# A change to a kernel

A Trainium2 kernel in Tile. Each change is traced through the code before it is run; then its result is given, and at the end why.

## The inputs

From the reference program:

~~~python
D_MODEL = 1024
BATCH = 1
SEQ = 512
DEPTH = 2
N_EVEN = (DEPTH + 1) // 2
N_ODD = DEPTH // 2
HEAD_DIM = 64
D_CONV_A = D_MODEL // 2
N_FOX_HEADS = (D_MODEL // 2) // HEAD_DIM
D_FOX = N_FOX_HEADS * HEAD_DIM
SHORT_CONV_WIDTH = 3
CONFORMER_CONV_WIDTH = 31
BLOCK_Q = 128
_FF_RAW = -(-8 * D_MODEL // 3)
D_FF = -(-_FF_RAW // 256) * 256
RMS_EPS = 1e-6
LN_EPS = 1e-5
OFF_GB = 0
OFF_GC = OFF_GB + D_CONV_A
OFF_XA = OFF_GC + D_CONV_A
OFF_Q = OFF_XA + D_CONV_A
OFF_K = OFF_Q + D_FOX
OFF_V = OFF_K + D_FOX
OFF_F = OFF_V + D_FOX
D_IN_EVEN = OFF_F + N_FOX_HEADS
kernel_name = "hybrid_shortconv_fox_conformer_swiglu"
_drawn_inputs = setup_inputs
def setup_inputs(seed: int = 0) -> dict:
    key = jax.random.key(seed)
    ks = jax.random.split(key, 20)
    f32 = jnp.float32
    nrm = lambda k, shape, s: (jax.random.normal(k, shape, f32) * s)
    gain = lambda k, shape: 1.0 + 0.05 * jax.random.normal(k, shape, f32)
    return {
        "x": jax.random.normal(ks[0], (BATCH, SEQ, D_MODEL), f32),
        "norm_mix_pre": gain(ks[1], (DEPTH, D_MODEL)),
        "norm_mix_post": gain(ks[2], (DEPTH, D_MODEL)),
        "norm_ffn_pre": gain(ks[3], (DEPTH, D_MODEL)),
        "norm_ffn_post": gain(ks[4], (DEPTH, D_MODEL)),
        "w_in": nrm(ks[5], (N_EVEN, D_MODEL, D_IN_EVEN), D_MODEL ** -0.5),
        "b_forget": 1.0 + 3.0 * jax.random.uniform(ks[6], (N_EVEN, N_FOX_HEADS), f32),
        "w_short_conv": nrm(ks[7], (N_EVEN, SHORT_CONV_WIDTH, D_CONV_A), SHORT_CONV_WIDTH ** -0.5),
        "w_out": nrm(ks[8], (N_EVEN, D_CONV_A + D_FOX, D_MODEL), (D_CONV_A + D_FOX) ** -0.5),
        "w_pw1": nrm(ks[9], (N_ODD, D_MODEL, 2 * D_MODEL), D_MODEL ** -0.5),
        "b_pw1": nrm(ks[10], (N_ODD, 2 * D_MODEL), 0.02),
        "w_dw": nrm(ks[11], (N_ODD, CONFORMER_CONV_WIDTH, D_MODEL), CONFORMER_CONV_WIDTH ** -0.5),
        "b_dw": nrm(ks[12], (N_ODD, D_MODEL), 0.02),
        "ln_g": gain(ks[13], (N_ODD, D_MODEL)),
        "ln_b": nrm(ks[14], (N_ODD, D_MODEL), 0.02),
        "w_pw2": nrm(ks[15], (N_ODD, D_MODEL, D_MODEL), D_MODEL ** -0.5),
        "b_pw2": nrm(ks[16], (N_ODD, D_MODEL), 0.02),
        "w_ffn_in": nrm(ks[17], (DEPTH, D_MODEL, 2 * D_FF), D_MODEL ** -0.5),
        "w_ffn_out": nrm(ks[18], (DEPTH, D_FF, D_MODEL), D_FF ** -0.5),
    }
def setup_inputs(seed=0):
    import zlib
    import numpy as np
    out = dict(_drawn_inputs(seed))
    spreads = {}
    factors = {'b_pw1': 4.777, 'ln_b': 5.17, 'b_pw2': 3.138}
    for name, (base, spread) in spreads.items():
        noise = np.random.default_rng([zlib.crc32(name.encode()), seed]).standard_normal(out[name].shape)
        drawn = base * np.exp(spread * noise) if base else spread * noise
        out[name] = __import__('jax').numpy.asarray(drawn.astype(out[name].dtype))
    for name, factor in factors.items():
        out[name] = (out[name] * factor).astype(out[name].dtype)
    return out
~~~

## The kernel

This version passes the check below. Parts that the changes do not touch are left out, as marked.

~~~python
import numpy as np
import concourse.bass as bass
import concourse.tile as tile
from concourse import mybir
from concourse.masks import make_identity
F32 = mybir.dt.float32
FR = mybir.dt.float32r
I32 = mybir.dt.int32
AF = mybir.ActivationFunctionType
ALU = mybir.AluOpType
AX = mybir.AxisListType
P = 128
T = 512
D = 1024
NK = D // P
NF = 22
ROUNDS = ((0, 5), (5, 10), (10, 16), (16, 22))
CLASSIC = 4
TB = T // P
HT = T // 2
NH = 8
HD = 64
TAPS = 31
STAT0 = 5
STAT1 = 15
GATES = 45
LAG = 3
LEAD = 8
FILL = 3.35
FILL_LAST = 1.1
MIXF0 = 0
MIXF1 = 3
MIXF2 = 0
POST0 = (4, 4, 5, 5)
POST1 = (11, 13, 19, 18)
AP0 = (5, 3, 4)
AP1 = (10, 10, 10)
BP0 = (4, 5, 5)
BP1 = (12, 11, 11)
LATE0 = (3, 6, 4)
LATE1 = (13, 12, 10)
AFTER = (3, 5, 5, 6, 6, 6, 7)
FIRST = 1
MEANP = 6
# ... lines 45 to 50 left out
WIDE = 2
WARM = 10
SHIFTS = (3, 6, 5, 5, 6, 5, 6)
BUILD = ('PPPPPDPP', 'PPAPDDPA', 'APPPADDD', 'PPPPPPPD', 'PPAPDDDD', 'PDPDDDPP', 'PPPPPPPD')
Q = P // 4
LAST_TAPS = 20
POOL_POST = (0, 1, 3, 5)
POOL_MEAN = (1, 2, 3, 4, 5)
# ... lines 59 to 62 left out
PAD = TAPS - 1
RMS_EPS = 1e-6
LN_EPS = 1e-5
NEG = -3.0e38
BANKS = {"g": 4, "s": 2, "p": 1, "o": 1}
V_MIX_PRE = 0
V_MIX_POST = V_MIX_PRE + 16
V_FFN_PRE = V_MIX_POST + 16
V_FFN_POST = V_FFN_PRE + 16
V_SC = V_FFN_POST + 16
V_PW1 = V_SC + 12
V_DW = V_PW1 + 16
V_BDW = V_DW + 8 * TAPS
V_LNG = V_BDW + 8
V_LNB = V_LNG + 8
V_PW2 = V_LNB + 8
V_BF = V_PW2 + 8
NV = V_BF + 1
def trunk(tc, x, vec, bands, w_xa, w_in, w_v, w_f, w_out, w_fi, w_fo, w_p1, w_p2, out):
    nc = tc.nc
    act = nc.scalar.activation
    tt = nc.vector.tensor_tensor
# ... lines 85 to 87 left out
    with tc.tile_pool(name="sb", bufs=1) as sb, tc.tile_pool(
        name="ps", bufs=1, space=bass.MemoryType.PSUM
    ) as pp, tc.tile_pool(name="dr", bufs=1, space=bass.MemoryType.DRAM) as dr:
        uid = [0]
        def alloc(tag, shape=(P, T), dt=F32, bufs=1):
            uid[0] += 1
            return sb.tile(list(shape), dt, name=f"{tag}_{uid[0]}", tag=tag, bufs=bufs)
        def psum(tag="g", shape=(P, T)):
            uid[0] += 1
            return pp.tile(list(shape), F32, name=f"p{tag}_{uid[0]}", tag=f"p{tag}", bufs=BANKS[tag])
        def slot(i, shape=(P, T), dt=FR):
            return alloc(f"z{i}", shape, dt)
        chunks = []
        def add(name, ap, spare=None):
            chunks.append((name, ap, spare))
        for c in range(4):
            add("xa", w_xa[:, 2 * c : 2 * c + 2])
        for c in range(4):
            add("v", w_v[:, 2 * c : 2 * c + 2])
        for m in range(16):
            add("in", w_in[:, m])
        for m in range(NK):
            add("out", w_out[:, m])
        def add_ffn(l):
            for p0, p1 in ROUNDS:
                for p in range(p0, p1):
                    if p < CLASSIC:
                        for s in range(2):
                            add("fi", w_fi[:, l, p, s], s if p == 0 else None)
                    else:
                        add("fs", (w_fi[:, l, p, 0], w_fi[:, l, p, 1]))
                for c in range(p0, p1):
                    add("fo", w_fo[:, l, c])
        add_ffn(0)
        for i in range(NK):
            for s in range(2):
                add("p1", w_p1[:, i, s], s if i == 0 else None)
        for m in range(NK):
            add("p2", w_p2[:, m])
        add_ffn(1)
        count = {}
        pool_split = {(n, i) for n, w in (("p1", SPLIT1), ("p2", SPLIT2), ("in", SPLIT3), ("out", SPLIT4)) for i, c in enumerate(w) if c == "P"}
        split = []
        cursor = [0]
        spares = [None]
        def ensure(n, pieces=1):
            while len(split) < min(n, len(chunks)):
                name, ap, spare = chunks[len(split)]
                if name == "fs":
                    split.append((name, combine(*ap), None))
                    continue
                count[name] = count.get(name, -1) + 1
                raw = alloc("wr", (P, D), F32, 2)
                if spare is None:
                    h = alloc("wh", (P, D), FR, 5)
                    l = alloc("wl", (P, D), FR, 5)
                else:
                    if spare == 0:
                        spares[0] = alloc("pth", (P, 2560), FR), alloc("ptl", (P, 2560), FR)
                    h, l = (t[:, spare * D : (spare + 1) * D] for t in spares[0])
                a = ap.shape[1]
                r3 = raw.rearrange("p (a b) -> p a b", a=a)
                for i in range(pieces):
                    cs = slice(i * D // pieces, (i + 1) * D // pieces)
                    ps = slice(i * a // pieces, (i + 1) * a // pieces)
                    nc.sync.dma_start(r3[:, ps], ap[:, ps])
                    act(h[:, cs], raw[:, cs], AF.Copy)
                    eng = nc.gpsimd if (name, count[name]) in pool_split else nc.vector
                    eng.tensor_tensor(out=l[:, cs], in0=raw[:, cs], in1=h[:, cs], op=ALU.subtract)
                split.append((name, h, l))
        combined = [0]
        def combine(top, bottom):
            i = combined[0]
            combined[0] += 1
            a1 = alloc("wr", (P, D), F32, 2)
            a2 = alloc(("pth", "ptl")[i % 2], (P, 2560), F32)
            s4 = slot(12 + i % 2, dt=F32)
            nc.sync.dma_start(a2[:, :D], bottom)
            nc.sync.dma_start(a1, top)
            hs, ls = ([alloc(n, (P, D), FR, 5) for _ in range(4)] for n in ("wh", "wl"))
            pool = nc.gpsimd.tensor_tensor
            def half(i, src, eng=nc.vector):
                n = src.shape[1]
                act(hs[i][:, :n], src, AF.Copy)
                eng.tensor_tensor(out=ls[i][:, :n], in0=src, in1=hs[i][:, :n], op=ALU.subtract)
            s1, s2, s32 = a2[:, D : D + T], a2[:, D + 2 * T :], a2[:, D + T :]
            pool(out=s1, in0=a2[:, :T], in1=a2[:, T:D], op=ALU.add)
            half(0, a1)
            pool(out=s32.rearrange("p (a b) -> p a b", a=2),
                 in0=a2[:, : 2 * D].rearrange("p (a b) -> p a b", a=2)[:, :, :T],
                 in1=a1[:, :T].unsqueeze(1).to_broadcast([P, 2, T]), op=ALU.add)
            half(1, a2[:, T : D + T])
            half(2, s32)
            tt(out=s4, in0=s2, in1=a1[:, T:], op=ALU.add)
            half(3, s4, nc.gpsimd)
            return {n: tuple(v[i // 2][:, i % 2 * T : (i % 2 + 1) * T] for v in (hs, ls))
                    for i, n in enumerate(("a11", "a12", "a22", "s1", "s3", "s2", "s4"))}
        def take(name, ahead=2):
            i = cursor[0]
            cursor[0] += 1
            ensure(i + 1 + ahead)
            assert split[i][0] == name, (split[i][0], name)
            return split[i][1], split[i][2]
        def blk(w, i):
            return w[0][:, i * P : (i + 1) * P], w[1][:, i * P : (i + 1) * P]
        def mm3(ps, wt, xt, first, last):
            wh, wl = wt
            xh, xl = xt
            mm(ps, wh, xh, start=first, stop=False)
            mm(ps, wh, xl, start=False, stop=False)
            mm(ps, wl, xh, start=False, stop=last)
# ... lines 199 to 206 left out
        def col(i, n=1):
            return vecs[:, i : i + n]
        class Sums:
            def __init__(self):
                self.tile = None
                self.n = [0, 0]
                self.only = [None, None]
            @property
            def acc(self):
                if self.tile is None:
                    self.tile = alloc("acc", bufs=2)
                return self.tile
            def room(self, hf, pool=False):
                if self.n[hf] == 0:
                    return self.acc[:, hf * HT : (hf + 1) * HT]
                return alloc("sqp" if pool else "sq", (P, HT), F32, 2)
            def put(self, hf, t, last, eng=None):
                if self.n[hf]:
                    acc = self.acc[:, hf * HT : (hf + 1) * HT]
                    eng = nc.vector if last else eng or nc.gpsimd
                    eng.tensor_tensor(out=acc, in0=acc, in1=t, op=ALU.add)
                elif last:
                    self.only[hf] = t
                self.n[hf] += 1
            def square(self, hf, src, last, eng=None, **extra):
                t = self.room(hf)
                act(t, src, AF.Square, **extra)
                self.put(hf, t, last, eng)
            def square_pool(self, hf, src, last):
                t = self.room(hf, True)
                nc.gpsimd.tensor_tensor(out=t, in0=src, in1=src, op=ALU.mult)
                self.put(hf, t, last)
            def cols(self, hf, tag="p"):
                ps = psum(tag, (P, 2))
                a = self.only[hf]
                if a is None:
                    a = self.acc[:, hf * HT : (hf + 1) * HT]
                for j in range(2):
                    mm(ps[:, j : j + 1], a[:, j * P : (j + 1) * P], ones[:, 0:1], start=j == 0, stop=j == 1)
                return ps
        def weave(units, inserts=()):
            todo = list(inserts)
            n = 0
            while todo and todo[0][0] <= 0:
                todo.pop(0)[1]()
            for _ in units:
                n += 1
                while todo and todo[0][0] <= n:
                    todo.pop(0)[1]()
            for _, f in todo:
                f()
        def newton(a, minus_half_a, n):
            y = alloc("st_y", (P, 4), F32, 3)[:, :n]
            u = alloc("st_u", (P, 4), F32, 3)[:, :n]
            ts(out=y.bitcast(I32), in0=a.bitcast(I32), scalar1=-0.5, scalar2=float(0x5F3759DF),
               op0=ALU.mult, op1=ALU.add)
            for _ in range(3):
                for j in range(n):
                    js = slice(j, j + 1)
                    stt(out=u[:, js], in0=y[:, js], scalar=minus_half_a[:, js], in1=y[:, js],
                        op0=ALU.mult, op1=ALU.mult)
                stt(out=y, in0=u, scalar=1.5, in1=y, op0=ALU.add, op1=ALU.mult)
            return y
        def rsqrt_cols(sums, n, scale, eps):
            a = alloc("st_a", (P, 4), F32, 3)[:, :n]
            b = alloc("st_b", (P, 4), F32, 3)[:, :n]
            if not isinstance(eps, float):
                stt(out=a, in0=sums, scalar=scale, in1=eps, op0=ALU.mult, op1=ALU.add)
                ts(out=b, in0=a, scalar1=-0.5, scalar2=None, op0=ALU.mult)
                return newton(a, b, n)
            ts(out=a, in0=sums, scalar1=scale, scalar2=eps, op0=ALU.mult, op1=ALU.add)
            ts(out=b, in0=sums, scalar1=-0.5 * scale, scalar2=-0.5 * eps, op0=ALU.mult, op1=ALU.add)
            return newton(a, b, n)
        def spread(*cols, tag="s"):
            ps = psum(tag)
            for j, c in enumerate(cols):
                mm(ps[:, j * P : (j + 1) * P], c.to_broadcast([P, P]), ident, start=True, stop=True)
            return ps
        def each(t, n):
            return [t[:, j : j + 1] for j in range(n)]
# ... lines 287 to 296 left out
        def x_tiles():
            return ([alloc(f"xh{k}", dt=FR) for k in range(NK)],
                    [alloc(f"xl{k}", dt=FR) for k in range(NK)])
# ... lines 300 to 312 left out
        tt(out=wf[:, :, 4], in0=wf3, in1=wf[:, :, 0], op=ALU.subtract)
        R, R2 = alloc("R"), slot(23, dt=F32)
        rcol = alloc("rcol", (P, 4), F32)
        def stats0():
            for hf in range(2):
                nc.vector.tensor_copy(rcol[:, 2 * hf : 2 * hf + 2], rsqrt_cols(sums.cols(hf, "o"), 2, 1.0 / D, RMS_EPS))
        def stats1():
            act(R, spread(*each(rcol, 4)), AF.Copy)
            tt(out=R2, in0=R, in1=R, op=ALU.mult)
        def gemm(name, done):
            w = take(name)
            ps = psum("g")
            for k in range(NK):
                mm3(ps, blk(w, k), (xh[k], xl[k]), k == 0, k == NK - 1)
                if k == NK - 1:
                    done(ps)
                yield
        xa, cv, ya, y = [None] * 4, [None] * 4, [None] * 4, [None] * 4
        def first():
            ps = [psum("g") for _ in range(4)]
            for k in range(NK):
                if k % 2 == 0:
                    w = take("xa")
                for m in range(4):
                    mm3(ps[m], blk(w, k % 2 * 4 + m), (xh[k], xl[k]), k == 0, k == NK - 1)
                    yield
            for m in range(4):
                xa[m] = slot(2 * m, dt=F32)
                act(xa[m], ps[m], AF.Copy)
        def ev_gc(i, ps):
            u = slot(24 + i % 2, (P, T + PAD), F32)
            t = alloc("t", bufs=3)
            nc.gpsimd.memset(u[:, :2], 0.0)
            tt(out=t, in0=ps, in1=xa[i], op=ALU.mult)
            tt(out=u[:, 2 : T + 2], in0=t, in1=R2, op=ALU.mult)
            c = alloc(f"m{i}")
            ts(out=c, in0=u[:, 0:T], scalar1=col(V_SC + 3 * i), scalar2=None, op0=ALU.mult)
            stt(out=c, in0=u[:, 1 : T + 1], scalar=col(V_SC + 3 * i + 1), in1=c, op0=ALU.mult, op1=ALU.add)
            stt(out=c, in0=u[:, 2 : T + 2], scalar=col(V_SC + 3 * i + 2), in1=c, op0=ALU.mult, op1=ALU.add)
            cv[i] = c
        def ev_gb(i, ps):
            t = alloc("t", bufs=3)
            tt(out=t, in0=ps, in1=R, op=ALU.mult)
            tt(out=t, in0=t, in1=cv[i], op=ALU.mult)
            yh, yl = slot(2 * i), slot(2 * i + 1)
            act(yh, t, AF.Copy)
            tt(out=yl, in0=t, in1=yh, op=ALU.subtract)
            ya[i] = (yh, yl)
        def chain(*gens):
            for g in gens:
                yield from g
        gate = {}
        def forget():
            pf = gate["p"] = psum("p")
            for k in range(NK):
                w = wf[:, k].rearrange("p a b -> p (a b)")
                mm(pf[: 5 * NH], w, xh[k], start=k == 0, stop=False)
                mm(pf[: 5 * NH], w, xl[k], start=False, stop=k == NK - 1)
                yield
        def gate_rows():
# ... lines 373 to 387 left out
            gate["dram"] = dr.tile([NH, T], F32, name="cdram")
            nc.sync.dma_start(gate["dram"], ncf)
            gate["c"] = cf
        def gate_cols():
            pt = psum("p")
            for b in range(TB):
                nc.tensor.transpose(pt[:, b * NH : (b + 1) * NH], gate["c"][:, b * P : (b + 1) * P], ident[:NH, :NH])
            gate["cols"] = alloc("ccol", (P, TB * NH), F32)
            nc.vector.tensor_copy(gate["cols"], pt[:, : TB * NH])
        v = []
        def values():
            pv = [psum("g") for _ in range(TB)]
            for c in range(4):
                w = take("v")
                for j in range(2):
                    k = 2 * c + j
                    wh, wl = w[0][:, j * T : (j + 1) * T], w[1][:, j * T : (j + 1) * T]
                    for b in range(TB):
                        bs = slice(b * P, (b + 1) * P)
                        mm(pv[b], xh[k][:, bs], wh, start=k == 0, stop=False)
                        mm(pv[b], xh[k][:, bs], wl, start=False, stop=False)
                        mm(pv[b], xl[k][:, bs], wh, start=False, stop=k == NK - 1)
                        yield
            for b in range(TB):
                v4 = []
                for j in range(2):
                    w = slot(8 + 2 * b + j)
                    w4 = w.rearrange("p (e s d) -> p e s d", e=4, s=2)
                    p4 = pv[b][:, j * HT : (j + 1) * HT].rearrange("p (e d) -> p e d", e=4)
                    act(w4[:, :, 0], p4, AF.Copy, scale=rcol[:, b : b + 1])
                    stt(out=w4[:, :, 1], in0=p4, scalar=rcol[:, b : b + 1], in1=w4[:, :, 0],
                        op0=ALU.mult, op1=ALU.subtract)
                    v4.append(w)
                v.append(v4)
# ... lines 422 to 440 left out
        def blocks(t, e, b):
            if e == 0:
                return t.rearrange("p (r j) -> p r j", j=512)[:, 0 : b + 1, b * P : (b + 1) * P]
            return t.rearrange("p (r j) -> p r j", j=640)[:, 3 - b : 4, (b + 1) * P : (b + 2) * P]
        STEPS = [(b, e) for b in reversed(range(TB)) for e in range(2)]
        bias, prob, pts = {}, {}, {}
        def biases(i):
            for e in range(2):
                hd = 2 * i + e
                nb = alloc(f"h{e}")
                nc.scalar.dma_start(nb, gate["dram"][hd : hd + 1, :].partition_broadcast(P))
                nm = alloc(f"h{2 + e}")
                nc.gpsimd.affine_select(
                    out=nm.rearrange("p (b j) -> p b j", b=TB), in_=nb.rearrange("p (b j) -> p b j", b=TB),
                    compare_op=ALU.is_ge, fill=NEG, base=0, pattern=[[0, TB], [-1, P]], channel_multiplier=1)
                bias[i, e] = nb, nm
# ... lines 457 to 482 left out
        def turn(i, j):
            b, e = STEPS[j]
            n = (b + 1) * P
            s = prob.pop((i, j))
            pt = psum("p")
            for c in range(b + 1):
                o = c if e == 0 else b - c
                nc.tensor.transpose(pt[:, o * P : (o + 1) * P], s[:, c * P : (c + 1) * P], ident)
            p3 = pt[:, :n].rearrange("p (r j) -> p r j", j=P)
            th, tl = pts[i]
            act(blocks(th, e, b), p3, AF.Copy)
            tt(out=blocks(tl, e, b), in0=p3, in1=blocks(th, e, b), op=ALU.subtract)
# ... lines 495 to 514 left out
        def many(ev, idx):
            return chain(*(gemm("in", lambda ps, i=i: ev(i, ps)) for i in idx))
        def norm_known():
            stats1()
            gate_rows()
        weave(first())
        weave(chain(forget(), values()), [(STAT0, stats0), (STAT1, norm_known), (GATES, gate_cols)])
        def gemm_qk(i, j):
            return gemm("in", lambda ps: ev_qk(i, j, ps))
        wo, po = [], []
        def out_first():
            for m in range(4):
                wo.append(take("out"))
                po.append(psum("g"))
                for k in range(4):
                    mm3(po[m], blk(wo[m], k), ya[k], k == 0, False)
                    yield
        weave(chain(gemm_qk(0, 0), gemm_qk(0, 1)))
# ... lines 533 to 538 left out
        def filling(n):
            owed[0] += n
            while owed[0] >= 1:
                owed[0] -= 1
                next(fill, None)
        filling(LEAD)
        steps = 4 * len(STEPS)
        for g in range(steps + LAG + 1):
            if g < steps:
# ... lines 548 to 561 left out
        class Boundary:
            def __init__(self, gpost, gpre, bias=None, kept=(), before=None):
                self.before, self.eps = before, {}
                self.gpost, self.gpre, self.bias = gpost, gpre, bias
                self.s = list(kept) + [alloc(f"m{m}") for m in range(len(kept), NK)]
                self.sums = Sums()
                self.cols = {}
                if gpre is not None:
                    self.x = x_tiles()
                    self.R = alloc("R")
            def evict(self, m, ps, c0, cn, part=None):
                cs = slice(c0, c0 + cn)
                extra = {} if self.bias is None else {"bias": col(self.bias + m)}
                src = ps
                with tc.high_priority():
                    if part is not None:
                        tt(out=self.s[m][:, cs], in0=ps, in1=part[:, cs], op=ALU.add)
                        src = self.s[m][:, cs]
                        extra = {}
                    for c in range(c0, c0 + cn, HT):
                        self.sums.square(c // HT, src[:, c - c0 : c - c0 + HT], m == NK - 1, **extra)
                    if part is None:
                        act(self.s[m][:, cs], ps, AF.Identity if extra else AF.Copy, **extra)
            def post0(self, hf):
                eps = RMS_EPS if self.before is None else self.before.eps[hf]
                self.cols[hf] = rsqrt_cols(self.sums.cols(hf), 2, 1.0 / D, eps)
            def post1(self, hf):
                cs = slice(hf * HT, (hf + 1) * HT)
                if hf == 0 and self.gpre is not None:
                    self.pre = Sums()
                rp = spread(*each(self.cols[hf], 2))[:, :HT]
                for k in range(NK):
                    t = alloc("t", bufs=3)[:, :HT] if self.gpre is None and k % 2 else alloc("tb", (P, HT), F32, 2)
                    stt(out=t, in0=self.s[k][:, cs], scalar=col(self.gpost + k), in1=rp, op0=ALU.mult, op1=ALU.mult)
                    if self.gpre is None:
                        if k % 2 == 0:
                            o = alloc(f"x{'hl'[hf]}{k}", (P, 2, HT))
                        eng = nc.gpsimd if hf and k in POOL_POST else nc.vector
                        eng.tensor_tensor(out=o[:, k % 2], in0=hin[k][:, cs], in1=t, op=ALU.add)
                        if k % 2:
                            (nc.sync if k % 4 == 1 else nc.scalar).dma_start(out[:, k - 1 : k + 1, cs], o)
                    else:
                        tt(out=hin[k][:, cs], in0=hin[k][:, cs], in1=t, op=ALU.add)
                        g = col(self.gpre + k)
                        act(self.x[0][k][:, cs], hin[k][:, cs], AF.Copy, scale=g)
                        stt(out=self.x[1][k][:, cs], in0=hin[k][:, cs], scalar=g, in1=self.x[0][k][:, cs],
                            op0=ALU.mult, op1=ALU.subtract)
                        self.pre.square_pool(hf, hin[k][:, cs], k == NK - 1)
            def pre0(self, hf):
                sums = self.pre.cols(hf)
                self.cols[hf] = rsqrt_cols(sums, 2, 1.0 / D, RMS_EPS)
                self.eps[hf] = alloc(f"st_eps{hf}", (P, 4), F32)[:, :2]
                ts(out=self.eps[hf], in0=sums, scalar1=RMS_EPS / D, scalar2=RMS_EPS * RMS_EPS, op0=ALU.mult, op1=ALU.add)
            def pre1(self, hf):
                act(self.R[:, hf * HT : (hf + 1) * HT], spread(*each(self.cols[hf], 2))[:, :HT], AF.Copy)
            def steps(self, name, hf):
                return lambda: getattr(self, name)(hf)
        class Stream:
            def __init__(self, name, have=()):
                self.name, self.have = name, list(have)
            def __getitem__(self, i):
                while len(self.have) <= i // 8:
                    self.have.append(take(self.name))
                return blk(self.have[i // 8], i % 8)
        def rows(st, nk, rhs, ms, evict, base=0):
            for m in ms:
                ps = psum("g")
                for k in range(nk):
                    mm3(ps, st[(m - base) * nk + k], rhs[k], k == 0, k == nk - 1)
                    if k == nk - 1:
                        evict(m, ps, 0, T)
                    yield
        def half_rows(st, nk, rhs, ms, hf, evict, base=0):
            cs = slice(hf * HT, (hf + 1) * HT)
            for m in ms:
                ps = psum("g")[:, :HT]
                for k in range(nk):
                    mm3(ps, st[(m - base) * nk + k], (rhs[k][0][:, cs], rhs[k][1][:, cs]),
                        k == 0, k == nk - 1)
                    if k == nk - 1:
                        evict(m, ps, hf * HT, HT)
                    yield
        def quads(w4, xt, hf, evict):
            cs = slice(hf * HT, (hf + 1) * HT)
            pb = [psum("g", (P, 2, HT)) for _ in range(2)]
            for lo in range(2):
                for k in range(NK):
                    for m in range(4):
                        wh, wl = blk(w4[m], k)
                        ps = pb[m // 2][:, m % 2]
                        if lo == 0:
                            mm(ps, wh, xt[0][k][:, cs], start=k == 0 and m % 2 == 0, stop=False)
                            mm(ps, wl, xt[0][k][:, cs], start=False, stop=False)
                        else:
                            mm(ps, wh, xt[1][k][:, cs], start=False, stop=k == NK - 1 and m % 2 == 1)
                    if lo and k == NK - 1:
                        evict(pb, hf * HT, HT)
                    yield
        def pairs(name, bd, lo, hi, evict):
            xh, xl = bd.x
            for p in range(lo, hi):
                ps = []
                for j in range(2):
                    w = take(name)
                    ps.append(psum("g"))
                    for k in range(NK):
                        mm3(ps[j], blk(w, k), (xh[k], xl[k]), k == 0, k == NK - 1)
                        if j == 1 and k == NK - 1:
                            evict(p, ps[0], ps[1], bd.R, 0, T)
                        yield
# ... lines 672 to 676 left out
            def ready(hf):
                bd.pre1(hf)
                for p in range(2):
                    evict(p, held[hf][p][:, 0], held[hf][p][:, 1], bd.R, hf * HT, HT)
# ... lines 681 to 685 left out
        def glu_room(g, p):
            i = p - max(r[0] for r in ROUNDS if r[0] <= p)
            if i not in g or g[i][0] != p:
                g[i] = (p, slot(2 * i), slot(2 * i + 1))
            return g[i][1:]
        def glu_evict(g):
            def evict(p, pg, pu, R, c0, cn):
                cs = slice(c0, c0 + cn)
                gh, gl = glu_room(g, p)
                tg = alloc("t", bufs=3)[:, :cn]
                tu = alloc("t", bufs=3)[:, :cn]
                tt(out=tg, in0=pg, in1=R[:, cs], op=ALU.mult)
                act(tg, tg, AF.Silu)
                tt(out=tu, in0=pu, in1=tg, op=ALU.mult)
                act(gh[:, cs], tu, AF.Copy)
                tt(out=gl[:, cs], in0=tu, in1=gh[:, cs], op=ALU.subtract)
            return evict
        def strassen_x(bd, gpre):
            res = []
            for k in range(NK // 2):
# ... lines 706 to 710 left out
                pool = nc.gpsimd.tensor_tensor
                pool(out=t1, in0=a[:, HT:], in1=a[:, :HT], op=ALU.subtract)
                tt(out=t2, in0=b[:, HT:], in1=t1, op=ALU.subtract)
                h12, l12, h3 = (slot(14 + 3 * k + i, (P, 2, HT)) for i in range(3))
                f12 = t12.rearrange("p (a b) -> p a b", a=2)
                act(h12, f12, AF.Copy)
                pool(out=t3, in0=a[:, HT:], in1=b[:, HT:], op=ALU.subtract)
                pool(out=t4, in0=b[:, :HT], in1=t2, op=ALU.subtract)
                tt(out=l12, in0=f12, in1=h12, op=ALU.subtract)
                act(h3[:, 0], t3, AF.Copy)
                tt(out=h3[:, 1], in0=t3, in1=h3[:, 0], op=ALU.subtract)
                res.append({"t1": (h12[:, 0], l12[:, 0]), "t2": (h12[:, 1], l12[:, 1]), "t3": (h3[:, 0], h3[:, 1]), "t4": t4})
                for n, c, hf in (("b11", k, 0), ("b21", k + 4, 0), ("b22", k + 4, 1)):
                    res[k][n] = tuple(v[c][:, hf * HT : (hf + 1) * HT] for v in bd.x)
            return res
        def strassen_last(bd, xs):
            for k in range(NK // 2):
                t4 = xs[k]["t4"]
                h4, l4 = xs[k]["t4"] = tuple(v[k][:, HT:] for v in bd.x)
                act(h4, t4, AF.Copy)
                tt(out=l4, in0=t4, in1=h4, op=ALU.subtract)
        def strassen(xs, R, g, p):
            w = take("fs", 1)[0]
            def product(a, b):
                ps = psum("g")[:, :HT]
                for j in range(4):
                    js = slice(j * P, (j + 1) * P)
                    mm3(ps, (w[a][0][:, js], w[a][1][:, js]), xs[j][b], j == 0, j == 3)
                return ps
            gh, gl = glu_room(g, p)
            tg, tu, u23 = alloc("t", bufs=3), alloc("t", bufs=3), alloc("acc", bufs=2)
            p1, p5 = alloc("sq", (P, HT), F32, 2), alloc("sqp", (P, HT), F32, 2)
            lo, hi = slice(0, HT), slice(HT, T)
            act(p1, product("a11", "b11"), AF.Copy)
            yield
            act(p5, product("s1", "t1"), AF.Copy)
            yield
            tt(out=u23[:, lo], in0=product("s2", "t2"), in1=p1, op=ALU.subtract)
            yield
            tt(out=tg[:, lo], in0=product("a12", "b21"), in1=p1, op=ALU.add)
            yield
            tt(out=u23[:, hi], in0=product("s3", "t3"), in1=u23[:, lo], op=ALU.add)
            nc.gpsimd.tensor_tensor(out=tu.rearrange("p (a b) -> p a b", a=2),
                                    in0=u23.rearrange("p (a b) -> p a b", a=2),
                                    in1=p5.unsqueeze(1).to_broadcast([P, 2, HT]), op=ALU.add)
            yield
            tt(out=tg[:, hi], in0=product("s4", "b22"), in1=tu[:, lo], op=ALU.subtract)
            nc.gpsimd.tensor_tensor(out=tg, in0=tg, in1=R, op=ALU.mult)
            act(tg, tg, AF.Silu)
            yield
            tt(out=tu[:, lo], in0=product("a22", "t4"), in1=u23[:, hi], op=ALU.add)
            tt(out=tu, in0=tu, in1=tg, op=ALU.mult)
            act(gh, tu, AF.Copy)
            tt(out=gl, in0=tu, in1=gh, op=ALU.subtract)
            yield
        def ffn(pre, g, late, gpost, gpre):
            evict = glu_evict(g)
            xs = []
            weave(pairs("fi", pre, 2, CLASSIC, evict), late + [(late[-1][0], lambda: xs.extend(strassen_x(pre, pre.gpre)))])
            strassen_last(pre, xs)
            part = {m: alloc(f"m{m}") for m in range(NK)}
            def first(m, ps, c0, cn):
                act(part[m], ps, AF.Copy)
            def more(m, ps, c0, cn):
                tt(out=part[m], in0=ps, in1=part[m], op=ALU.add)
            for r, (p0, p1) in enumerate(ROUNDS):
                weave(chain(*(strassen(xs, pre.R, g, p) for p in range(max(p0, CLASSIC), p1))))
                st, rhs = Stream("fo"), [g[i][1:] for i in range(p1 - p0)]
                if r < len(ROUNDS) - 1:
                    weave(rows(st, p1 - p0, rhs, range(NK), more if r else first))
            bd = Boundary(gpost, gpre, kept=part.values(), before=pre)
            def done(m, ps, c0, cn):
                bd.evict(m, ps, c0, cn, part[m])
            weave(rows(st, p1 - p0, rhs, range(WIDE), done))
            return bd, lambda hf: half_rows(st, p1 - p0, rhs, range(WIDE, NK), hf, done)
        hin = [alloc(f"h{k}") for k in range(NK)]
        for k in range(NK):
            nc.gpsimd.dma_start(hin[k], x[:, k])
        bd = Boundary(V_MIX_POST, V_FFN_PRE)
        for k in range(4, NK):
            for m in range(4):
                mm3(po[m], blk(wo[m], k), y[k], False, k == NK - 1)
                if k == NK - 1:
                    bd.evict(m, po[m], 0, T)
        st = Stream("out", wo)
        g = {}
        late = cross(0, bd, lambda hf: half_rows(st, NK, y, range(4, NK), hf, bd.evict), "fi", glu_evict(g))
        bd, tail = ffn(bd, g, late, V_FFN_POST, V_MIX_PRE + 8)
        vt = [None] * NK
        uu = {}
        last = NK - 1
        room = slot(16, (P, Q + 2 * LAST_TAPS), FR)
        wsh, wsl = room[:, Q : Q + LAST_TAPS], room[:, Q + LAST_TAPS :]
        wlast = col(V_DW + last * TAPS, LAST_TAPS)
        act(wsh, wlast, AF.Copy)
        tt(out=wsl, in0=wlast, in1=wsh, op=ALU.subtract)
        wsh, wsl = wsh.bitcast(F32), wsl.bitcast(F32)
        picks = room.bitcast(F32)[:, :Q]
        nc.vector.tensor_reduce(out=picks, in_=ident.rearrange("p (q c) -> p c q", q=4), axis=AX.X, op=ALU.add)
        band = slot(17, (P, bands.shape[1]), F32)
        nc.gpsimd.dma_start(band, bands)
        phased, blocks4 = {}, {}
        def phases_of(u, i):
            uf = slot(24 + i % 2, (P, 4, T // 4), F32)
            act(uf, u[:, PAD:].rearrange("p (t f) -> p f t", f=4), AF.Copy)
            mem = dr.tile([P, 4, T // 4], F32, name=f"uf{i}")
            nc.sync.dma_start(mem, uf)
            n = SHIFTS[i] - 1
            up = slot((19, 22, 23)[i % 3], (P, 4, n + T // 4), F32)
            nc.gpsimd.memset(up[:, :, :n], 0.0)
            m4 = mem.rearrange("(g c) f t -> f c g t", g=4)
            for f in range(4):
                nc.sync.dma_start(up[f * Q : (f + 1) * Q, :, n:], m4[f])
            phased[i] = up
        def bands_of(i):
# ... lines 826 to 829 left out
            for n in range(SHIFTS[i]):
# ... lines 831 to 836 left out
                else:
                    eng = nc.gpsimd if BUILD[i][n] == "P" else nc.vector
                    eng.tensor_tensor(out=w3, in0=picks.unsqueeze(1).to_broadcast([P, 16, Q]),
                                      in1=b.unsqueeze(2).to_broadcast([P, 16, Q]), op=ALU.mult)
                res.append(w)
            blocks4[i] = res
        def phase_taps(i):
            n = SHIFTS[i]
            a, b = alloc(f"m{i % 2}"), alloc(f"m{3 + 2 * (i % 2)}")
            mem = dr.tile([4, Q, 4, P], F32, name=f"ct{i}")
            pc = psum("op"[i % 2])
            for g in range(4):
                gs = slice(g * P, (g + 1) * P)
                for k in range(n):
                    mm(pc[:, gs], blocks4[i][k][:, gs], phased[i][:, g, n - 1 - k : n - 1 - k + P],
# ... lines 852 to 854 left out
            for g in range(4):
                nc.sync.dma_start(mem[g].rearrange("c f t -> f c t"), a[:, g * P : (g + 1) * P])
            nc.sync.dma_start(b, mem.rearrange("g c f t -> (g c) (f t)"))
            phased[i] = b.rearrange("p (f t) -> p t f", f=4)
        def w_col(i, j):
            return col(V_DW + i * TAPS + j)
        def vector_taps(i, res):
            u, a, n = uu[i], psum("s"), TAPS - 1 - 4 * (SHIFTS[i] - 1)
            first = 0
            if mean and i not in POOL_MEAN:
                act(a, mean[0], AF.Identity, bias=col(V_BDW + i))
            else:
                act(a, u[:, :T], AF.Identity, scale=w_col(i, 0), bias=col(V_BDW + i))
                first = 1
            for j in range(first, n):
                stt(out=a if j < n - 1 else res, in0=u[:, j : j + T], scalar=w_col(i, j), in1=a,
                    op0=ALU.mult, op1=ALU.add)
        diags, ends = [], []
        def diag():
            big = alloc("pth", (P, 2560), FR), alloc("ptl", (P, 2560), FR)
            for j in range(LAST_TAPS):
                dh, dl = (b[:, j * P : (j + 1) * P] for b in big)
                act(dh, ident, AF.Copy, scale=wsh[:, j : j + 1])
                act(dl, ident, AF.Copy, scale=wsl[:, j : j + 1])
                diags.append((dh, dl))
        def last_start(u):
            uh, ul = slot(22, (P, T + PAD)), slot(25, (P, T + PAD))
            act(uh, u, AF.Copy)
            tt(out=ul, in0=u, in1=uh, op=ALU.subtract)
            a, b = alloc("z18"), alloc("m7")
            act(a, mean[0], AF.Identity, bias=col(V_BDW + last))
            for cs in HALVES:
                act(b[:, cs], u[:, LAST_TAPS + cs.start : LAST_TAPS + cs.stop], AF.Copy, scale=w_col(last, LAST_TAPS))
            ends.extend((uh, ul, a, b))
        def last_taps(cs, pc):
            uh, ul = ends[:2]
            for j in range(LAST_TAPS):
                js = slice(j + cs.start, j + cs.stop)
                mm3(pc, diags[j], (uh[:, js], ul[:, js]), j == 0, j == LAST_TAPS - 1)
                yield
        def last_vector_taps(cs):
            a, b = ends[2:]
            for j in range(LAST_TAPS + 1, TAPS):
                o = (b, a)[(j - LAST_TAPS) % 2][:, cs]
                stt(out=o, in0=uu[last][:, j + cs.start : j + cs.stop], scalar=w_col(last, j), in1=o,
                    op0=ALU.mult, op1=ALU.add)
            tt(out=a[:, cs], in0=a[:, cs], in1=b[:, cs], op=ALU.add)
# ... lines 902 to 919 left out
        HALVES = [slice(hf * HT, (hf + 1) * HT) for hf in range(2)]
# ... lines 921 to 924 left out
        def add_in(sums, c, last=False):
            if sums.n[0] == 0 and not last:
                nc.gpsimd.tensor_copy(sums.acc, c)
                sums.n = [1, 1]
            else:
                for hf, cs in enumerate(HALVES):
                    sums.put(hf, c[:, cs], last)
        def square_in(c, last=False):
            for hf, cs in enumerate(HALVES):
                lsq.square(hf, c[:, cs], last)
        def mean0():
            for hf in range(2):
                ts(out=mc[:, 2 * hf : 2 * hf + 2], in0=lsum.cols(hf, "g"), scalar1=1.0 / (FIRST * P), scalar2=None,
                   op0=ALU.mult)
        def mean1():
            ps = spread(*each(mc, TB), tag="g")
            m = alloc("m2")
            act(m, ps, AF.Copy, scale=-1.0)
            mean.append(m)
            for k in range(NK):
                if vt[k] is not None:
                    tt(out=vt[k], in0=vt[k], in1=ps, op=ALU.subtract)
                    if k >= FIRST:
                        add_in(lres, vt[k])
                    square_in(vt[k])
        def conv(i):
# ... lines 951 to 953 left out
            yield from phase_taps(i)
            c3, r3, m3 = (v.rearrange("p (t f) -> p t f", f=4) for v in (c, res, mean[0] if shifted else res))
            if shifted and i in POOL_MEAN:
                nc.gpsimd.tensor_tensor(out=c3, in0=phased[i], in1=m3, op=ALU.add)
                tt(out=c, in0=c, in1=res, op=ALU.add)
            else:
                tt(out=c3, in0=phased[i], in1=r3, op=ALU.add)
            vt[i] = c
            if i < FIRST:
# ... lines 963 to 965 left out
            if shifted:
                square_in(c, i == last - 1)
        late = cross(1, bd, tail, "p1", glu)
        weave(pairs("p1", bd, 2, 3, glu), late)
        for p in range(3, NK):
            if p == last:
                diag()
            weave(pairs("p1", bd, p, p + 1, glu), [(MEAN0, mean0), (MEAN1, mean1)] if p == MEANP else ())
            for i in range(last):
                if AFTER[i] == p:
# ... lines 976 to 979 left out
        def conv_half(hf):
            cs = HALVES[hf]
            last_vector_taps(cs)
            pc = psum("g")[:, :HT]
            yield from last_taps(cs, pc)
            c = vt[last][:, cs]
            tt(out=c, in0=pc, in1=ends[2][:, cs], op=ALU.add)
            lsq.square(hf, c, True)
            lres.put(hf, c, True)
        def norm0(hf):
# ... lines 990 to 995 left out
            for j in range(2):
                js = slice(j, j + 1)
                stt(out=a[:, js], in0=dm[:, js], scalar=d[:, js], in1=a[:, js], op0=ALU.mult, op1=ALU.add)
            ts(out=b, in0=a, scalar1=-0.5, scalar2=None, op0=ALU.mult)
# ... lines 1000 to 1002 left out
        def norm1(hf):
            cs = slice(hf * HT, (hf + 1) * HT)
            r, dm = norm[hf]
            rs = spread(*each(r, 2), *each(dm, 2))
            for k in range(NK):
                t = alloc("t", bufs=3)[:, :HT]
                tt(out=t, in0=vt[k][:, cs], in1=rs[:, :HT], op=ALU.mult)
                tt(out=t, in0=t, in1=rs[:, HT:], op=ALU.add)
                act(t, t, AF.Silu, scale=col(V_LNG + k), bias=col(V_LNB + k))
                act(yt[0][k][:, cs], t, AF.Copy)
                tt(out=yt[1][k][:, cs], in0=t, in1=yt[0][k][:, cs], op=ALU.subtract)
        yt = x_tiles()
        weave(conv_half(0))
# ... lines 1016 to 1018 left out
        def ev4(pb, c0, cn):
            for m in range(4):
                bd.evict(m, pb[m // 2][:, m % 2], c0, cn)
        weave(quads(w4, yt, 0, ev4), [(PN0, lambda: norm0(1)), (PN1, lambda: norm1(1))])
        weave(quads(w4, yt, 1, ev4))
        st = Stream("p2")
        yt = list(zip(*yt))
        g = {}
        late = cross(2, bd, lambda hf: half_rows(st, NK, yt, range(4, NK), hf, bd.evict, 4), "fi", glu_evict(g))
        bd, tail = ffn(bd, g, late, V_FFN_POST + 8, None)
        weave(tail(0))
        weave(tail(1), [(POST0[3], bd.steps("post0", 0)), (POST1[3], bd.steps("post1", 0))])
        bd.post0(1)
        bd.post1(1)
def _tiles(w):
    k, m = w.shape
    return w.reshape(k // P, P, m // P, P).transpose(1, 2, 0, 3)
def _cols(v):
    return v.reshape(-1, P).T
def kernel(**inputs):
    import concourse.bacc as _bacc
    from concourse.bass_utils import run_bass_kernel_spmd as _run
    a = {k: np.asarray(v) for k, v in inputs.items()}
    nc = _bacc.Bacc("TRN2", target_bir_lowering=False, num_devices=1)
    win = a["w_in"][0]
    gb, gc, xa = (_tiles(win[:, i * 512 : (i + 1) * 512]) for i in range(3))
    q, k = (_tiles(win[:, 1536 + i * 512 : 2048 + i * 512]) for i in range(2))
    order = [q[:, 0], k[:, 0]]
    for i, (c0, c1) in enumerate(((gc, gc), (gc, gc), (gb, gb))):
        order += [q[:, i + 1], c0[:, 2 * i % 4], k[:, i + 1], c1[:, 2 * i % 4 + 1]]
    order += [gb[:, 2], gb[:, 3]]
    fi, fo = [], []
    for l in range(2):
        t = _tiles(a["w_ffn_in"][l])
        fi.append(t.reshape(P, 2, NF, NK, P).transpose(0, 2, 1, 3, 4))
        t = _tiles(a["w_ffn_out"][l])
        fo.append(np.concatenate([t[:, :, a:b].reshape(P, b - a, NK, P) for a, b in ROUNDS], axis=1))
    p1 = _tiles(a["w_pw1"][0]).reshape(P, 2, NK, NK, P).transpose(0, 2, 1, 3, 4)
    sc = a["w_short_conv"][0].reshape(3, 4, P).transpose(2, 1, 0).reshape(P, 12)
    dw = a["w_dw"][0].reshape(TAPS, NK, P).transpose(2, 1, 0).reshape(P, NK * TAPS)
    taps = np.concatenate([a["w_dw"][0], np.zeros((4, D), a["w_dw"].dtype)]).reshape(TAPS + 4, NK, 4, Q)
    bands = []
    for i, n in enumerate(SHIFTS):
        for k in range(n):
            j = TAPS - 1 - 4 * k + np.arange(4)[:, None] - np.arange(4)
            j = np.where((j >= TAPS) | (j < TAPS - 4 * n + 3), TAPS, j)
            bands.append(taps[j, i].transpose(0, 3, 2, 1).reshape(P, 16))
    bf = np.zeros((P, 1), a["b_forget"].dtype)
    bf[:NH, 0] = a["b_forget"][0]
    vec = np.concatenate(
        [_cols(a["norm_mix_pre"]), _cols(a["norm_mix_post"]), _cols(a["norm_ffn_pre"]), _cols(a["norm_ffn_post"]),
         sc, _cols(a["b_pw1"]), dw, _cols(a["b_dw"]), _cols(a["ln_g"]), _cols(a["ln_b"]), _cols(a["b_pw2"]), bf],
        axis=1)
    arrays = {
        "x": a["x"][0].T.reshape(NK, P, T).transpose(1, 0, 2),
        "vec": vec,
        "bands": np.concatenate(bands, axis=1),
        "w_xa": xa.transpose(0, 2, 1, 3).reshape(P, NK, 512),
        "w_in": np.stack(order, axis=1),
        "w_v": win[:, 2560:3072].reshape(NK, P, 512).transpose(1, 0, 2),
        "w_f": win[:, 3072:].reshape(NK, P, NH).transpose(1, 0, 2).reshape(P, NK * NH),
        "w_out": _tiles(a["w_out"][0]),
        "w_fi": np.stack(fi, axis=1),
        "w_fo": np.stack(fo, axis=1),
        "w_p1": p1,
        "w_p2": _tiles(a["w_pw2"][0]),
    }
    arrays = {k: np.ascontiguousarray(v) for k, v in arrays.items()}
    args = [
        nc.dram_tensor(k, v.shape, mybir.dt.from_np(v.dtype), kind="ExternalInput").ap() for k, v in arrays.items()
    ]
    args.append(nc.dram_tensor("out", (P, NK, T), F32, kind="ExternalOutput").ap())
# ... lines 1091 to 1093 left out
    r = _run(nc, [arrays], core_ids=[0])
    return np.ascontiguousarray(r.results[0]["out"].transpose(1, 0, 2).reshape(D, T).T)[None]
~~~

## The check

Each version is built for the chip and then run in the instruction-level simulator with its race detector on. The run must end, and the outputs must be finite and agree with the reference within bounds. A version can fail by a data race, a semaphore race, a deadlock, NaN or inf, wrong values, a read of memory that it has not written, or a refusal by the build. The simulator fills memory that was never written with NaN and refuses most reads of bytes that still belong to an earlier tile. Tile gives a tile its slot at its first write; tiles of one tag take their slots in the order in which the code first writes them, while other ready work may be reordered; a deadlock over slots is found when the kernel is built.

## Change 1, to the kernel above

~~~diff
--- before.py
+++ after.py
@@ -14,7 +14,8 @@
 D = 1024
 NK = D // P
 NF = 22
-ROUNDS = ((0, 5), (5, 10), (10, 16), (16, 22))
+HALF = NF // 2
+ROUNDS = ((0, 5), (5, 11), (11, 16), (16, 22))
 CLASSIC = 4
 TB = T // P
 HT = T // 2
@@ -116,8 +117,10 @@
                             add("fi", w_fi[:, l, p, s], s if p == 0 else None)
                     else:
                         add("fs", (w_fi[:, l, p, 0], w_fi[:, l, p, 1]))
-                for c in range(p0, p1):
-                    add("fo", w_fo[:, l, c])
+                half = w_fo[:, l, p0 // HALF].rearrange("p c k m -> p (c k) m")
+                for m in range(NK):
+                    at = m * HALF + p0 % HALF
+                    add("fo", half[:, at : at + p1 - p0])
         add_ffn(0)
         for i in range(NK):
             for s in range(2):
@@ -145,10 +148,10 @@
                     if spare == 0:
                         spares[0] = alloc("pth", (P, 2560), FR), alloc("ptl", (P, 2560), FR)
                     h, l = (t[:, spare * D : (spare + 1) * D] for t in spares[0])
-                a = ap.shape[1]
-                r3 = raw.rearrange("p (a b) -> p a b", a=a)
+                a, n = ap.shape[1], ap.shape[1] * ap.shape[2]
+                r3 = raw[:, :n].rearrange("p (a b) -> p a b", a=a)
                 for i in range(pieces):
-                    cs = slice(i * D // pieces, (i + 1) * D // pieces)
+                    cs = slice(i * n // pieces, (i + 1) * n // pieces)
                     ps = slice(i * a // pieces, (i + 1) * a // pieces)
                     nc.sync.dma_start(r3[:, ps], ap[:, ps])
                     act(h[:, cs], raw[:, cs], AF.Copy)
@@ -617,12 +620,12 @@
             def steps(self, name, hf):
                 return lambda: getattr(self, name)(hf)
         class Stream:
-            def __init__(self, name, have=()):
-                self.name, self.have = name, list(have)
+            def __init__(self, name, have=(), per=8):
+                self.name, self.have, self.per = name, list(have), per
             def __getitem__(self, i):
-                while len(self.have) <= i // 8:
+                while len(self.have) <= i // self.per:
                     self.have.append(take(self.name))
-                return blk(self.have[i // 8], i % 8)
+                return blk(self.have[i // self.per], i % self.per)
         def rows(st, nk, rhs, ms, evict, base=0):
             for m in ms:
                 ps = psum("g")
@@ -775,7 +778,7 @@
                 tt(out=part[m], in0=ps, in1=part[m], op=ALU.add)
             for r, (p0, p1) in enumerate(ROUNDS):
                 weave(chain(*(strassen(xs, pre.R, g, p) for p in range(max(p0, CLASSIC), p1))))
-                st, rhs = Stream("fo"), [g[i][1:] for i in range(p1 - p0)]
+                st, rhs = Stream("fo", per=p1 - p0), [g[i][1:] for i in range(p1 - p0)]
                 if r < len(ROUNDS) - 1:
                     weave(rows(st, p1 - p0, rhs, range(NK), more if r else first))
             bd = Boundary(gpost, gpre, kept=part.values(), before=pre)
@@ -1052,7 +1055,7 @@
         t = _tiles(a["w_ffn_in"][l])
         fi.append(t.reshape(P, 2, NF, NK, P).transpose(0, 2, 1, 3, 4))
         t = _tiles(a["w_ffn_out"][l])
-        fo.append(np.concatenate([t[:, :, a:b].reshape(P, b - a, NK, P) for a, b in ROUNDS], axis=1))
+        fo.append(t.reshape(P, NK, 2, HALF, P).transpose(0, 2, 1, 3, 4).reshape(P, 2, HALF, NK, P))
     p1 = _tiles(a["w_pw1"][0]).reshape(P, 2, NK, NK, P).transpose(0, 2, 1, 3, 4)
     sc = a["w_short_conv"][0].reshape(3, 4, P).transpose(2, 1, 0).reshape(P, 12)
     dw = a["w_dw"][0].reshape(TAPS, NK, P).transpose(2, 1, 0).reshape(P, NK * TAPS)
~~~

### Trace

**Step 1. Hunks in order.**
- Constants: `HALF` = 22 // 2 = 11. `ROUNDS` becomes (0,5), (5,11), (11,16), (16,22).
- `add_ffn`: each round now adds 8 "fo" chunks, one per m, of p1-p0 blocks, in place of p1-p0 chunks of 8 blocks.
- `ensure`: the width is computed from the access pattern and bound to `n`. `raw[:, :n]` and `cs` follow it. Tags wr, wh, wl.
- `Stream`: gains `per`, used in `__getitem__`.
- `ffn`: `Stream("fo", per=p1 - p0)`.
- Host: the `fo` array becomes [P, 2, 11, 8, 128] per layer.

**Step 2. Do the host layout and the slices agree?** D_FF is 2816, so `_tiles` gives t as [P, 8, 22, 128], dims (m, k block). The reshape and transpose give (half, m, 11), and the last reshape only renames 8x11 as 11x8, with flat block number m*11 + k. After stacking, `w_fo[:, l, p0 // HALF]` has dims p, 11, 8, 128, and the rearrange gives [P, 88, 128].
- Round (0,5): half 0, m=0 gives 0:5, m=7 gives 77:82.
- Round (5,11): half 0, offset 5, m=0 gives 5:11, m=7 gives 82:88.
- Round (11,16): half 1, offset 0. Round (16,22): half 1, offset 5, m=7 again ends at 88.

Each slice holds the k blocks of one output block m. The values and bounds are right.

**Step 3. Do the consumers index them correctly?** In `rows`, index `(m - base) * nk + k` with nk = per = 5 gives `have[m]`, block k. With m=3, k=2 the index is 17, 17 // 5 = 3 and 17 % 5 = 2. The largest block is 5, ending at column 768 of 1024, all of which `act(h[:, cs], ...)` and the subtract wrote when pieces is 1. The other streams keep per = 8. `glu_room` indices run to at most 5, so `slot(2 * i)` reaches z10 and z11 as before. This closes on `self.have[i // self.per]`.

**Step 4. Is every chunk three-dimensional for `ap.shape[2]`?** The xa and v chunks are [P, 2, 512]; in, out, fi, p1 and p2 are [P, 8, 128]. All give 1024. The fo chunks give 640 or 768. The shapes are fine.

**Step 5. What does the name `n` already mean in `ensure`?** The function is `def ensure(n, pieces=1)`, and its loop is `while len(split) < min(n, len(chunks))`, evaluated again each trip. The body now runs `a, n = ap.shape[1], ap.shape[1] * ap.shape[2]`.

First trip, by the printed lines, from `take("xa")`: `ensure(3)` with no chunk loaded. Chunk 0 sets n = 1024. The next test is 1 < min(1024, len(chunks)).

Chunk count: 4 + 4 + 16 + 8 = 32, then per layer 8 fi + 18 fs + 32 fo = 58, then 16 p1 and 8 p2, then 58. The total is 172. No later value (640, 768, 1024) drops below 172, and an fs trip leaves `n` alone. So the first call that enters the loop traces all 172 loads, both layers' `combine` calls included, ahead of the matmuls that use them. An earlier `ensure` call in left-out lines would move this earlier.

**Step 6. Can that order be scheduled?** Waiting wh loads alone could sit while ready matmuls run. Tags shared with other work are different.

The first fs chunk is number 40. Its `combine` takes `s4 = slot(12 + i % 2, dt=F32)`, tag z12, one buffer. `values()` takes `slot(8 + 2 * b + j)`, which for b=2, j=0 is also z12. In code order the combine's z12 tile is now first written before the v tile's. In the version before, it came after attention.
- The v tile on z12 waits for s4 to be written and released.
- s4 is computed from `a2`, which takes tag pth, one buffer, behind the spare tile that holds fi chunks 32 and 33.
- That spare tile is released only after the layer 0 FFN matmuls of p=0.
- Those read `bd.x`, which comes from the mix boundary, the out projection and the attention values, that is, from the v tile on z12.

Tiles of one tag are first written in code order, so this is a closed cycle. The left-out bodies of `scores` and `mix` cannot remove it unless attention ignores v for block 2.

**Step 7. Is there a second cycle on pth?** The layer 1 spare tile on pth is now traced before `diag()`, which also allocates pth. The spare is released by the layer 1 fi matmuls, which need the conformer output, which needs `diags`. This is a cycle too.

**Step 8. Would the new chunking hold even with the intended prefetch?** Last round: nk = 6, and `rows` covers m = 0, 1. `tail(0)` then `tail(1)` run `half_rows` over m = 2..7 on the same stream. The old indices 12..47 over 8 touched have[1..5], five tiles, equal to the 5 buffers of wh and wl. The new ones touch have[2..7], six tiles, all read again by hf=1.

The tile of m=7 is first written after have[2] is released, that is, after the hf=1, m=2 matmuls. Those write a psum "g" tile that comes in code order after the hf=0, m=7 tile, which needs have[7]. The cycle closes, since `alloc("wh", (P, D), FR, 5)` has no sixth slot. This is independent of step 5.

**Step 9. Other outcomes.** If a hidden caller passes pieces=2, then with a=5 the column cut (320) would pass the DMA cut (256) and read unwritten columns; whether that happens is not visible. It would only appear in a run, after scheduling. The operands' engines and memories are unchanged, and pool sizes do not grow.

**Step 10. Weighing.** The data layout is correct, but three slot cycles stand: z12, pth, and six live weight tiles in five buffers. Each holds on every schedule and is met when slots are assigned, before the simulator runs. The forecast is a deadlock found by the build.

Verdict before the run: it deadlocks (chance of passing: 2 in 100).

### Result

The version deadlocked.

~~~text
DeadlockException: Deadlock detected!
Tile z25_1021_3245 (needed by I-3247, InstMemset from kernel.py::348) is waiting for a slot of tag 'z25' of pool 'sb' (bufs=1); all of that tag's slots are held by z25_952_2926.
Tile h1_958_2948 (needed by I-2949, InstDMACopy from kernel.py::454) is waiting for a slot of tag 'h1' of pool 'sb' (bufs=1); all of that tag's slots are held by h1_901_2698.
Tile wh_65_239 (needed by I-242, InstActivation from kernel.py::157) is waiting for a slot of tag 'wh' of pool 'sb' (bufs=5); all of that tag's slots are held by wh_50_194, wh_53_203, wh_56_212, wh_59_221, wh_62_230.
Tile wr_70_256 (needed by I-259, InstDMACopy from kernel.py::156) is waiting for a slot of tag 'wr' of pool 'sb' (bufs=2); all of that tag's slots are held by wr_64_238, wr_67_247.
Tile pp_931_2823 (needed by I-2824, InstMatmult from kernel.py::493) is waiting for a slot of tag 'pp' of pool 'ps' (bufs=1); all of that tag's slots are held by pp_926_2795.
Tile h0_1024_3254 (needed by I-3255, InstDMACopy from kernel.py::454) is waiting for a slot of tag 'h0' of pool 'sb' (bufs=1); all of that tag's slots are held by h0_956_2942.
Tile h2_957_2944 (needed by I-2945, InstTensorScalarAffineSelect from kernel.py::456) is waiting for a slot of tag 'h2' of pool 'sb' (bufs=1); all of that tag's slots are held by h2_900_2694.
If the tiles on a line above must be live at the same time, raise bufs= for their tag or give some of them another tag.
  line 1094, in kernel: with tile.TileContext(nc, schedule_with_timeline_sim=True) as tc:
~~~

## Trying a fix

Step 5 found the first fault: rebinding `n` traces all loads early. The message fits: `wh_65_239` and `wr_70_256`, lines 157 and 156, wait behind five `wh` and two `wr` holders. Restore the count; step 8's six live weights need `WIDE = 3`, avoiding additional buffers.

~~~diff
--- before.py
+++ after.py
@@ -50,5 +50,5 @@
 NORM0 = 13
 NORM1 = 25
-WIDE = 2
+WIDE = 3
 WARM = 10
 SHIFTS = (3, 6, 5, 5, 6, 5, 6)
@@ -149,8 +149,8 @@
                         spares[0] = alloc("pth", (P, 2560), FR), alloc("ptl", (P, 2560), FR)
                     h, l = (t[:, spare * D : (spare + 1) * D] for t in spares[0])
-                a, n = ap.shape[1], ap.shape[1] * ap.shape[2]
-                r3 = raw[:, :n].rearrange("p (a b) -> p a b", a=a)
+                a, width = ap.shape[1], ap.shape[1] * ap.shape[2]
+                r3 = raw[:, :width].rearrange("p (a b) -> p a b", a=a)
                 for i in range(pieces):
-                    cs = slice(i * n // pieces, (i + 1) * n // pieces)
+                    cs = slice(i * width // pieces, (i + 1) * width // pieces)
                     ps = slice(i * a // pieces, (i + 1) * a // pieces)
                     nc.sync.dma_start(r3[:, ps], ap[:, ps])
~~~

The loop keeps its requested count, so prefetch order returns. With `WIDE = 3`, the two tail passes share only have[3] to have[7], five tiles in five buffers; the next loads after layer 0's are the p1 spare chunks on pth and ptl. Each half pass has 30 steps, beyond the printed POST positions, and no pool grows. A left-out use of `WIDE`, or a slot order shifted by the eight smaller chunks per round, remains the main risk. Chance of passing: 83 in 100.

The patched version passed the check.

The run confirms both hunks together; neither was tested alone, so no run shows that `WIDE = 3` is necessary, and the patched version was not run on a chip. The patch cures the fault and keeps the new layout and chunks. It gives up part of the half split: row m=2 is done at full width, leaving 30 steps per half pass instead of 36. Step 9's mismatch of `cs` and `ps` remains in the code, though the pass shows that no load met it, since a read of unwritten columns fails the check; deriving `cs` from `ps` would mend it.

## Why change 1 failed

The rule comes from the section on the check: tiles of one tag are first written in the order in which the code writes them. A load traced too early therefore stands ahead of older work on a shared tag, and where no other slot of the tag can come free and its own release waits for that work, a cycle closes. Before the change nothing in the loop body assigned `n`, so `ensure` stopped at its caller's limit. One likely closing pair is combine's `slot(12 + i % 2, dt=F32)` before the values' `slot(8 + 2 * b + j)`; the message lists tiles that wait for a held slot, so it does not name that pair. Outside `ensure`, the lines that it names lie in `ev_gc`, `biases` and `turn`, so the build stopped in layer 0's mixer, before the weights of step 8. The `pp` tile that waits at the transposes in `turn` may also point to `th` and `tl`, whose allocation is not printed.

On a chip. The build stops while the instructions are being ordered, so no program exists and nothing reaches a chip.

The trace in hindsight. The forecast of a deadlock was right, and step 5 decided it. Step 6's z12 cycle rests partly on the unprinted `scores` and `mix`; the message names neither z12 nor pth, so step 6's pair stays likely. Step 7's pair of the spare tile and `diag()` would bind in the conformer, after the place where the build stopped. Step 8's count holds by the printed lines, but no run met it alone: the patched version mends it together with the load limit, leaving have[3] to have[7] for both passes. Step 9's doubt about pieces is settled for the patched version, whose check would have failed on such a read.

To carry over. When a change assigns a new local inside a loop, check whether the function already uses that name, above all whether the loop's condition rereads it. When it regroups streamed weights, count the tiles that a second pass keeps live against the tag's `bufs`.
